# Reordered issue of the GLU and S5-branch stage, with earlier preparation of the HGRN branch operands

A Trainium2 kernel in Tile, reviewed for correctness before it was run.

## The reference

~~~python
import math
import jax, jax.numpy as jnp
from jax import lax
import numpy as np
D_MODEL = 1024
BATCH = 1
SEQ = 512
DEPTH = 1
DEC_BATCH = 8
DEC_SEQ = 4
PAST_LEN = 4096
PAGE_SIZE = 128
S5_GROUP = 16
S5_WIDTH = D_MODEL // 2
S5_GROUPS = S5_WIDTH // S5_GROUP
S5_STATE = 64
S5_DT_MIN = 0.001
S5_DT_MAX = 0.1
HG_HEADS = 8
HG_DK = D_MODEL // HG_HEADS
HG_DV = D_MODEL // HG_HEADS
HG_KEY_WIDTH = HG_HEADS * HG_DK
HG_VAL_WIDTH = HG_HEADS * HG_DV
HG_CHUNK = 32
D_FF = 4 * D_MODEL
IN_COLS = S5_WIDTH + 2 * HG_KEY_WIDTH + 2 * HG_VAL_WIDTH + 2 * D_MODEL
SPLIT_POINTS = [S5_WIDTH,
                S5_WIDTH + HG_KEY_WIDTH,
                S5_WIDTH + 2 * HG_KEY_WIDTH,
                S5_WIDTH + 2 * HG_KEY_WIDTH + HG_VAL_WIDTH,
                S5_WIDTH + 2 * HG_KEY_WIDTH + 2 * HG_VAL_WIDTH,
                S5_WIDTH + 2 * HG_KEY_WIDTH + 2 * HG_VAL_WIDTH + D_MODEL]
NORM_EPS = 1e-6
kernel_name = "s5_hgrn2_gated_parallel_decoder_step"
f32 = jnp.float32
def rms_norm(x, g):
    xf = x.astype(f32)
    y = xf * lax.rsqrt(jnp.mean(xf * xf, axis=-1, keepdims=True) + NORM_EPS)
    return (y * g.astype(f32)).astype(x.dtype)
def s5_discretise(a_re, a_im, log_dt, b_re, b_im):
    dt = jnp.exp(log_dt)[:, None]
    mag = jnp.exp(dt * a_re)
    ab_re = mag * jnp.cos(dt * a_im)
    ab_im = mag * jnp.sin(dt * a_im)
    den = a_re * a_re + a_im * a_im
    nr = ab_re - 1.0
    ni = ab_im
    coef_re = (nr * a_re + ni * a_im) / den
    coef_im = (ni * a_re - nr * a_im) / den
    bb_re = coef_re[..., None] * b_re - coef_im[..., None] * b_im
    bb_im = coef_re[..., None] * b_im + coef_im[..., None] * b_re
    return ab_re, ab_im, bb_re, bb_im
def s5_combine(e1, e2):
    a1r, a1i, b1r, b1i = e1
    a2r, a2i, b2r, b2i = e2
    ar = a1r * a2r - a1i * a2i
    ai = a1r * a2i + a1i * a2r
    br = a2r * b1r - a2i * b1i + b2r
    bi = a2r * b1i + a2i * b1r + b2i
    return (ar, ai, br, bi)
def s5_mixer(u, h0_re, h0_im, a_re, a_im, log_dt, b_re, b_im, c_re, c_im, d, w_glu, b_glu):
    bsz, L, _ = u.shape
    uf = u.astype(f32)
    ug = uf.reshape(bsz, L, S5_GROUPS, S5_GROUP)
    ab_re, ab_im, bb_re, bb_im = s5_discretise(a_re.astype(f32), a_im.astype(f32), log_dt.astype(f32),
                                               b_re.astype(f32), b_im.astype(f32))
    bu_re = jnp.einsum('gnc,blgc->blgn', bb_re, ug)
    bu_im = jnp.einsum('gnc,blgc->blgn', bb_im, ug)
    shp = (bsz, L, S5_GROUPS, S5_STATE)
    elems = (jnp.broadcast_to(ab_re, shp), jnp.broadcast_to(ab_im, shp), bu_re, bu_im)
    pr, pi, sr, si = lax.associative_scan(s5_combine, elems, axis=1)
    h0r = h0_re.astype(f32)[:, None]
    h0i = h0_im.astype(f32)[:, None]
    h_re = pr * h0r - pi * h0i + sr
    h_im = pr * h0i + pi * h0r + si
    y = (jnp.einsum('gcn,blgn->blgc', c_re.astype(f32), h_re)
         - jnp.einsum('gcn,blgn->blgc', c_im.astype(f32), h_im))
    y = y.reshape(bsz, L, S5_WIDTH) + d.astype(f32) * uf
    y = jax.nn.gelu(y)
    y = y * jax.nn.sigmoid(y @ w_glu.astype(f32) + b_glu.astype(f32))
    return y.astype(u.dtype), h_re[:, -1], h_im[:, -1]
def hgrn2_mixer(q_raw, f_raw, i_raw, g_raw, s0, lb, norm_g):
    bsz, L, _ = q_raw.shape
    C = math.gcd(L, HG_CHUNK)
    nc = L // C
    q = jax.nn.silu(q_raw.astype(f32))
    f = lb.astype(f32) + (1.0 - lb.astype(f32)) * jax.nn.sigmoid(f_raw.astype(f32))
    log_f = jnp.log(f)
    k = 1.0 - f
    v = i_raw.astype(f32)
    def to_chunks(t, width):
        return jnp.moveaxis(t.reshape(bsz, nc, C, HG_HEADS, width), 1, 0)
    xs = (to_chunks(q, HG_DK), to_chunks(k, HG_DK), to_chunks(v, HG_DV), to_chunks(log_f, HG_DK))
    causal = jnp.tril(jnp.ones((C, C), dtype=bool))
    def chunk_step(S, chunk):
        qc, kc, vc, lfc = chunk
        b = jnp.cumsum(lfc, axis=1)
        o_inter = jnp.einsum('bthk,bhkv->bthv', qc * jnp.exp(b), S)
        diff = b[:, :, None] - b[:, None, :]
        decay = jnp.exp(jnp.where(causal[None, :, :, None, None], diff, -jnp.inf))
        scores = jnp.einsum('bthk,bshk,btshk->btsh', qc, kc, decay)
        o_intra = jnp.einsum('btsh,bshv->bthv', scores, vc)
        b_last = b[:, -1]
        S_new = (jnp.exp(b_last)[..., None] * S
                 + jnp.einsum('bshk,bshv->bhkv', kc * jnp.exp(b_last[:, None] - b), vc))
        return S_new, o_inter + o_intra
    S_fin, o = lax.scan(chunk_step, s0.astype(f32), xs)
    o = jnp.moveaxis(o, 0, 1).reshape(bsz, L, HG_HEADS, HG_DV)
    o = o * lax.rsqrt(jnp.mean(o * o, axis=-1, keepdims=True) + NORM_EPS) * norm_g.astype(f32)
    o = o * jax.nn.silu(g_raw.astype(f32).reshape(bsz, L, HG_HEADS, HG_DV))
    return o.reshape(bsz, L, HG_VAL_WIDTH).astype(q_raw.dtype), S_fin
def trunk_layer(x, s5_h0_re, s5_h0_im, hg_s0, lb,
                norm_mix_pre, norm_mix_post, norm_mlp_pre, norm_mlp_post, w_in, b_in,
                s5_a_re, s5_a_im, s5_log_dt, s5_b_re, s5_b_im, s5_c_re, s5_c_im, s5_d, s5_w_glu, s5_b_glu,
                hg_norm, w_br_s5, w_br_hg, w_out, w_up, w_down):
    h = rms_norm(x, norm_mix_pre)
    proj = h @ w_in + b_in
    u, q, f, i, g, gate_s5, gate_hg = jnp.split(proj, SPLIT_POINTS, axis=-1)
    y_s5, s5_re, s5_im = s5_mixer(u, s5_h0_re, s5_h0_im, s5_a_re, s5_a_im, s5_log_dt,
                                  s5_b_re, s5_b_im, s5_c_re, s5_c_im, s5_d, s5_w_glu, s5_b_glu)
    y_hg, hg_s = hgrn2_mixer(q, f, i, g, hg_s0, lb, hg_norm)
    merged = jax.nn.sigmoid(gate_s5) * (y_s5 @ w_br_s5) + jax.nn.sigmoid(gate_hg) * (y_hg @ w_br_hg)
    x = x + rms_norm(merged @ w_out, norm_mix_post)
    h2 = rms_norm(x, norm_mlp_pre)
    m = jnp.square(jax.nn.relu(h2 @ w_up)) @ w_down
    x = x + rms_norm(m, norm_mlp_post)
    return x, s5_re, s5_im, hg_s
def setup_inputs(seed: int = 0) -> dict:
    key = jax.random.key(seed)
    ks = jax.random.split(key, 32)
    nrm = lambda k, shp, s: jax.random.normal(k, shp, f32) * s
    n_idx = jnp.arange(S5_STATE, dtype=f32)
    a_re = -0.5 + nrm(ks[10], (DEPTH, S5_GROUPS, S5_STATE), 0.01)
    a_im = math.pi * n_idx[None, None, :] + nrm(ks[11], (DEPTH, S5_GROUPS, S5_STATE), 0.01)
    log_dt = jax.random.uniform(ks[12], (DEPTH, S5_GROUPS), f32,
                                math.log(S5_DT_MIN), math.log(S5_DT_MAX))
    return {
        "x_prompt": nrm(ks[0], (BATCH, SEQ, D_MODEL), 1.0),
        "x_sample": nrm(ks[1], (DEC_BATCH, DEC_SEQ, D_MODEL), 1.0),
        "state_s5_re": nrm(ks[2], (DEPTH, DEC_BATCH, S5_GROUPS, S5_STATE), 0.3),
        "state_s5_im": nrm(ks[3], (DEPTH, DEC_BATCH, S5_GROUPS, S5_STATE), 0.3),
        "state_hg": nrm(ks[4], (DEPTH, DEC_BATCH, HG_HEADS, HG_DK, HG_DV), 0.3),
        "norm_mix_pre": 1.0 + nrm(ks[5], (DEPTH, D_MODEL), 0.02),
        "norm_mix_post": 1.0 + nrm(ks[6], (DEPTH, D_MODEL), 0.02),
        "norm_mlp_pre": 1.0 + nrm(ks[7], (DEPTH, D_MODEL), 0.02),
        "norm_mlp_post": 1.0 + nrm(ks[8], (DEPTH, D_MODEL), 0.02),
        "w_in": nrm(ks[9], (DEPTH, D_MODEL, IN_COLS), D_MODEL ** -0.5),
        "b_in": nrm(ks[13], (DEPTH, IN_COLS), 0.01),
        "s5_a_re": a_re,
        "s5_a_im": a_im,
        "s5_log_dt": log_dt,
        "s5_b_re": nrm(ks[14], (DEPTH, S5_GROUPS, S5_STATE, S5_GROUP), S5_GROUP ** -0.5),
        "s5_b_im": nrm(ks[15], (DEPTH, S5_GROUPS, S5_STATE, S5_GROUP), S5_GROUP ** -0.5),
        "s5_c_re": nrm(ks[16], (DEPTH, S5_GROUPS, S5_GROUP, S5_STATE), S5_STATE ** -0.5),
        "s5_c_im": nrm(ks[17], (DEPTH, S5_GROUPS, S5_GROUP, S5_STATE), S5_STATE ** -0.5),
        "s5_d": nrm(ks[18], (DEPTH, S5_WIDTH), 0.5),
        "s5_w_glu": nrm(ks[19], (DEPTH, S5_WIDTH, S5_WIDTH), S5_WIDTH ** -0.5),
        "s5_b_glu": nrm(ks[20], (DEPTH, S5_WIDTH), 0.01),
        "hg_lb_logits": nrm(ks[21], (DEPTH + 1, HG_KEY_WIDTH), 0.1),
        "hg_norm": 1.0 + nrm(ks[22], (DEPTH, HG_DV), 0.02),
        "w_br_s5": nrm(ks[23], (DEPTH, S5_WIDTH, D_MODEL), S5_WIDTH ** -0.5),
        "w_br_hg": nrm(ks[24], (DEPTH, HG_VAL_WIDTH, D_MODEL), HG_VAL_WIDTH ** -0.5),
        "w_out": nrm(ks[25], (DEPTH, D_MODEL, D_MODEL), D_MODEL ** -0.5),
        "w_up": nrm(ks[26], (DEPTH, D_MODEL, D_FF), D_MODEL ** -0.5),
        "w_down": nrm(ks[27], (DEPTH, D_FF, D_MODEL), D_FF ** -0.5),
    }
def reference(x_prompt, x_sample, state_s5_re, state_s5_im, state_hg,
              norm_mix_pre, norm_mix_post, norm_mlp_pre, norm_mlp_post, w_in, b_in,
              s5_a_re, s5_a_im, s5_log_dt, s5_b_re, s5_b_im, s5_c_re, s5_c_im, s5_d, s5_w_glu, s5_b_glu,
              hg_lb_logits, hg_norm, w_br_s5, w_br_hg, w_out, w_up, w_down):
    lb_all = jnp.cumsum(jax.nn.softmax(hg_lb_logits.astype(f32), axis=0), axis=0)
    xp, xs = x_prompt, x_sample
    p_re, p_im, p_hg, s_re, s_im, s_hg = [], [], [], [], [], []
    for l in range(DEPTH):
        w = (norm_mix_pre[l], norm_mix_post[l], norm_mlp_pre[l], norm_mlp_post[l], w_in[l], b_in[l],
             s5_a_re[l], s5_a_im[l], s5_log_dt[l], s5_b_re[l], s5_b_im[l], s5_c_re[l], s5_c_im[l],
             s5_d[l], s5_w_glu[l], s5_b_glu[l], hg_norm[l], w_br_s5[l], w_br_hg[l], w_out[l],
             w_up[l], w_down[l])
        bsz = xp.shape[0]
        xp, r, im, hg = trunk_layer(xp,
                                    jnp.zeros((bsz, S5_GROUPS, S5_STATE), f32),
                                    jnp.zeros((bsz, S5_GROUPS, S5_STATE), f32),
                                    jnp.zeros((bsz, HG_HEADS, HG_DK, HG_DV), f32),
                                    lb_all[l], *w)
        p_re.append(r); p_im.append(im); p_hg.append(hg)
        xs, r, im, hg = trunk_layer(xs, state_s5_re[l], state_s5_im[l], state_hg[l], lb_all[l], *w)
        s_re.append(r); s_im.append(im); s_hg.append(hg)
    return (xp, xs, jnp.stack(p_re), jnp.stack(p_im), jnp.stack(p_hg),
            jnp.stack(s_re), jnp.stack(s_im), jnp.stack(s_hg))
_first_inputs = setup_inputs
def setup_inputs(seed=0):
    import zlib
    import numpy as np
    out = dict(_first_inputs(seed))
    spreads = {}
    factors = {}
    for name, (base, spread) in spreads.items():
        noise = np.random.default_rng([zlib.crc32(name.encode()), seed]).standard_normal(out[name].shape)
        drawn = base * np.exp(spread * noise) if base else spread * noise
        out[name] = __import__('jax').numpy.asarray(drawn.astype(out[name].dtype))
    for name, factor in factors.items():
        out[name] = (out[name] * factor).astype(out[name].dtype)
    return out
_narrow_inputs = setup_inputs
def setup_inputs(seed=0):
    out = dict(_narrow_inputs(seed))
    wider = {'norm_mix_post': 4.11,
     'norm_mlp_pre': 4.8,
     'norm_mlp_post': 5.77,
     's5_a_re': 4.55,
     's5_b_glu': 12.0,
     'hg_norm': 5.18}
    for name, times in wider.items():
        mean = out[name].mean()
        out[name] = (mean + times * (out[name] - mean)).astype(out[name].dtype)
    return out
_drawn_inputs = setup_inputs
def setup_inputs(seed=0):
    import zlib
    import numpy as np
    out = dict(_drawn_inputs(seed))
    spreads = {}
    factors = {'s5_b_glu': 4.379}
    for name, (base, spread) in spreads.items():
        noise = np.random.default_rng([zlib.crc32(name.encode()), seed]).standard_normal(out[name].shape)
        drawn = base * np.exp(spread * noise) if base else spread * noise
        out[name] = __import__('jax').numpy.asarray(drawn.astype(out[name].dtype))
    for name, factor in factors.items():
        out[name] = (out[name] * factor).astype(out[name].dtype)
    return out
~~~

## The kernel before

This version passed the check below.

Parts that the change does not touch are left out, as marked.

~~~python
from contextlib import ExitStack
import numpy as np
import concourse.bass as bass
import concourse.tile as tile
from concourse import mybir
from concourse._compat import with_exitstack
F32 = mybir.dt.float32
F32R = mybir.dt.float32r
I32 = mybir.dt.int32
U8 = mybir.dt.uint8
AF = mybir.ActivationFunctionType
ALU = mybir.AluOpType
ET = mybir.EngineType
PSUM = bass.MemoryType.PSUM
DRAM = bass.MemoryType.DRAM
P = 128
NT = 544
HT = 272
NP_ = 512
NS = 32
EPS = 1e-6
WAHEAD, EAHEAD = 100, 50
# ... lines 23 to 25 left out
MAGIC = 12582912.0
INV_PI = 0.3183098861837907
PI_A = 3.140625
PI_B = 9.67502593994140625e-4
PI_C = 1.509957990978376432e-7
EXP_C = [1.0 / 5040, 1.0 / 720, 1.0 / 120, 1.0 / 24, 1.0 / 6, 0.5, 1.0]
SIN_C = [1.0 / 6227020800, -1.0 / 39916800, 1.0 / 362880, -1.0 / 5040, 1.0 / 120, -1.0 / 6]
COS_C = [-1.0 / 87178291200, 1.0 / 479001600, -1.0 / 3628800, 1.0 / 40320, -1.0 / 720, 1.0 / 24, -0.5]
# ... lines 34 to 36 left out
def layer(ctx, tc, a, o):
    nc = tc.nc
    V, S, G = nc.vector, nc.scalar, nc.gpsimd
    mm = nc.tensor.matmul
    cp = ctx.enter_context(tc.tile_pool(name="const", bufs=1))
    wts = ExitStack()
    wp = wts.enter_context(tc.tile_pool(name="wts", bufs=2, side="right"))
    big = ctx.enter_context(tc.tile_pool(name="big", bufs=1))
    kept = ExitStack()
    kp = kept.enter_context(tc.tile_pool(name="s5keep", bufs=1))
    dp = ctx.enter_context(tc.tile_pool(name="dram", bufs=1, space=DRAM))
    psd = ctx.enter_context(tc.tile_pool(name="psd", bufs=2, space=PSUM))
    pss = ctx.enter_context(tc.tile_pool(name="pss", bufs=4, space=PSUM))
    def const(name, dt=F32, q=None):
        src = a[name]
        t = cp.tile(list(src.shape), dt, tag=name, name=name)
        (q or nc.scalar).dma_start(out=t, in_=src)
        return t
    def scratch(name):
        return pss.tile([P, 512], F32, tag="s", name=name)
# ... lines 57 to 65 left out
    MUL, ADD, SUB = ALU.mult, ALU.add, ALU.subtract
    def weights(src, name, res=None, ahead=WAHEAD):
# ... lines 68 to 74 left out
        with tc.high_priority(offset=ahead):
            wt = wp.tile([P, n], F32, tag="wt", name=f"wt_{name}", bufs=3)
            nc.sync.dma_start(out=wt, in_=src)
            wh = (res or wp).tile([P, n], F32R, tag="wh", name=f"wh_{name}")
            wl = (res or wp).tile([P, n], F32R, tag="wl", name=f"wl_{name}")
# ... lines 80 to 83 left out
    def halves(x):
        return [x[:, 0:HT], x[:, HT:NT]]
    def dense(ps, wh, wl, xs, first=True, last=True):
        n = len(xs)
        for k, (xh, xl) in enumerate(xs):
            c = slice(k * P, (k + 1) * P)
            f, l = first and k == 0, last and k == n - 1
            for w, x, st, sp in ((wh, xh, f, False), (wh, xl, False, False), (wl, xh, False, l)):
                for i in range(2):
                    mm(ps[:, i, 0:int(np.prod(x[i].shape[1:]))], lhsT=w[:, c], rhs=x[i], start=st, stop=sp)
    def dense_half(ps, ws, xs, hf, ks=None):
        n = len(xs)
        for k in range(n) if ks is None else ks:
# ... lines 97 to 101 left out
    def dense_tile(name):
        return psd.tile([P, 2, 512], F32, tag="d", name=name)
    def split(hi, lo, src):
        S.copy(hi, src)
        tt(lo, src, hi.bitcast(F32), SUB)
# ... lines 107 to 114 left out
    eps_t = cp.tile([P, 1], F32, tag="eps", name="eps_t")
    V.memset(eps_t, EPS)
    eps_h = cp.tile([P, 1], F32, tag="epsh", name="eps_h")
    eps_v = cp.tile([P, 1], F32, tag="epsv", name="eps_v")
    V.memset(eps_v, (8 * EPS) ** 0.5 * EPS)
    zero_t = cp.tile([P, 1], F32, tag="zero", name="zero_t")
    V.memset(zero_t, 0.0)
    scr1 = cp.tile([P, 1], F32, tag="scr1", name="scr1")
    V.memset(eps_h, -0.5 * EPS)
    def pair_k(name, n=8, tags="h", pool=None):
        return [tuple((pool or big).tile([P, NT], F32R, tag=f"{tags}{p}{k}", name=f"{name}{p}{k}") for p in "hl")
# ... lines 126 to 140 left out
    def exp_steps(dst, src, pool, name):
        w = src.shape[1]
        xc, n, r, p = (pool.tile([P, 32], F32, tag=f"e{i}", name=f"e{i}_{name}", bufs=1)[:, 0:w] for i in range(4))
        e2 = pool.tile([P, w], I32, tag="e4", name=f"e4_{name}", bufs=1)
# ... lines 145 to 159 left out
    one_t = cp.tile([P, 1], F32, tag="one", name="one_t")
    V.memset(one_t, 1.0)
    masks = cp.tile([P, 5, 8, 16], U8, tag="masks", name="masks")
    dmask = cp.tile([P, 8, 32], U8, tag="dmask", name="dmask")
# ... lines 164 to 176 left out
    gp = hin.enter_context(tc.tile_pool(name="hin", bufs=2, reuse_waits="tile"))
    def group_tiles(g):
        return {n: gp.tile([P, 2, NT], F32, tag=n, name=f"{n}_{g}", bufs=3) for n in ("q", "f", "k", "v")}
    T0 = group_tiles(0)
    first = ExitStack()
    np0 = first.enter_context(tc.tile_pool(name="norm0", bufs=2, reuse_waits="tile", side="right"))
    up_ = first.enter_context(tc.tile_pool(name="uin", bufs=4, reuse_waits="tile", side="right"))
    x = [[gp.tile([P, 4, HT], F32, tag=n, name=f"x{hf}{n}", bufs=3) for n in t] for hf, t in enumerate(("qf", "kv"))]
    us = [gp.tile([P, 2 * NT], F32, tag=n, name=f"u{n}", bufs=3) for n in "qfkv"]
# ... lines 186 to 194 left out
    def squares0(hf, k):
        d = n0[hf]
        if k == 0:
            d["acc"] = np0.tile([P, 2, HT], F32, tag=f"acc{hf}", name=f"acc0_{hf}", bufs=1)
        d[k] = d["acc"] if k == 0 else np0.tile([P, 2, HT], F32, tag="sq", name=f"sq0_{hf}_{k}", bufs=3)
# ... lines 200 to 208 left out
    def rstd0(hf):
        d = n0[hf]
        d["r"] = np0.tile([P, HT], F32, tag="rstd", name=f"r0_{hf}")
        q2 = np0.tile([P, HT], F32, tag="rq2", name=f"rq2_n0_{hf}")
        rstd(d["r"], q2, d["ps"])
    def scaled(hf, *ks):
        for k in ks:
            t = n0[hf][f"t{k}"] = np0.tile([P, HT], F32, tag="t", name=f"t0_{hf}_{k}", bufs=4)
            stt(t, x[hf][k // 4][:, k % 4], gains[:, 0, k:k + 1], n0[hf]["r"], MUL, MUL)
        for k in ks:
            S.copy(hs_[k][0][:, hf * HT:hf * HT + HT], n0[hf][f"t{k}"])
    def rest0(hf, *ks):
        for k in ks:
            hi, lo = (z[:, hf * HT:hf * HT + HT] for z in hs_[k])
# ... lines 223 to 225 left out
    w_yhg = big.tile([P, 8 * NT], F32R, tag="yhg", name="w_yhg")
    def w_load(m):
        own = m in (3, 12)
        t = (up_ if own else wp).tile([P, 1024], F32, tag="wt", name=f"wt_in{m}", bufs=2 if own else 3)
        nc.sync.dma_start(out=t, in_=a["w_in"][m].rearrange("p a b -> p (a b)"))
        wraw[m] = t
        if m < 4:
            wu[m] = tuple(up_.tile([P, 1024], F32R, tag=f"w{p}", name=f"w{p}_in{m}") for p in "hl")
# ... lines 234 to 242 left out
    u_d = dp.tile([8, 16, 32, 80], F32, tag="u_d", name="u_d")
# ... lines 244 to 246 left out
    ups = {}
    def u_part(m, hf, *ks):
        if 0 in ks:
            ups[m, hf] = dense_tile(f"ps_u{m}_{hf}")
# ... lines 251 to 260 left out
    lb = cp.tile([P, 8], F32, tag="lb", name="lb")
    lb1 = cp.tile([P, 8], F32, tag="lb1", name="lb1")
    le = np0.tile([P, 2, 8], F32, tag="le", name="le", bufs=1)
    mx = np0.tile([P, 8], F32, tag="mx", name="mx", bufs=1)
# ... lines 265 to 279 left out
    def forget_out(hf):
        for i in range(2):
            sg = gp.tile([P, 2, HT], F32, tag="sg", name=f"sg{12 + i}_{hf}")[:, 0]
# ... lines 283 to 288 left out
    warm = np0.tile([P, 512], F32, tag="warm", name="warm", bufs=1)
# ... lines 290 to 363 left out
    yhg = big.tile([P, 8, NT], F32, tag="yhg", name="yhg")
    def inproj(m):
# ... lines 366 to 368 left out
        return ps
    def dense_steps(ps, wh, wl, xs):
        for k in range(8):
            c = slice(k * P, (k + 1) * P)
# ... lines 373 to 392 left out
    def hgrn_in(g, gp):
        T = group_tiles(g) if g else T0
        def forget(i):
# ... lines 396 to 398 left out
            with tc.high_priority(offset=EAHEAD):
                sg = gp.tile([P, 2, HT], F32, tag="sg", name=f"sg{m}")
# ... lines 401 to 404 left out
        def query(i):
            m = 4 + 2 * g + i
            ps = yield from inproj(m)
            with tc.high_priority(offset=EAHEAD):
                sg = gp.tile([P, 2, HT], F32, tag="sg", name=f"sg{m}")
# ... lines 410 to 421 left out
    def hgrn_gate(h, gp):
        m = 28 + h
        ps = yield from inproj(m)
        sg = gp.tile([P, 2, HT], F32, tag="sg", name=f"sg{m}")
# ... lines 426 to 430 left out
    def hgrn_core(g, T, hp, scT, scS, qm):
# ... lines 432 to 434 left out
        qp = hp.tile([P, 2, NT], F32, tag="qp", name=f"qp{g}", bufs=2)
        tots = [f.rearrange("p d t -> p (d t)")]
        for L in range(7):
            n = NT >> (L + 1) if L < 2 else NP_ >> (L + 1)
            t = hp.tile([P, 2, n], F32, tag=f"tot{L}", name=f"tot{L}_{g}", bufs=2)
# ... lines 440 to 446 left out
        vt = hp.tile([P, 2, 4, P], F32, tag="vt", name=f"vt{g}")
        kt2 = hp.tile([P, 2, 4, P], F32, tag="kt2", name=f"kt2{g}")
# ... lines 449 to 455 left out
        ob = hp.tile([P, 2, NS], F32, tag="ob", name=f"ob{g}")
        vs = hp.tile([NS, 2, P], F32, tag="vs", name=f"vs{g}")
        vk = hp.tile([P, 2, 2, P], F32R, tag="vk", name=f"vk{g}")
# ... lines 459 to 467 left out
        def sample_tokens():
            rep = hp.tile([P, 2, 2, 4, NS], F32, tag="rep", name=f"rep{g}")
# ... lines 470 to 476 left out
            S.copy(vk, pt)
            for j, c in ((0, slice(32, 64)), (0, slice(96, 128)), (1, slice(64, 128))):
                tt(vk[c, j], pt[c, j], vk[c, j].bitcast(F32), SUB)
        so = {}
        def sample_state(i):
            h = 2 * g + i
            s0 = hp.tile([P, 8, P], F32, tag="s0", name=f"s0_{h}", bufs=2)
# ... lines 484 to 486 left out
            for b in range(8):
                r = slice(32 * (b % 4), 32 * (b % 4) + 32)
                mm(pst[r], lhsT=qm[:, i, 32 * b:32 * b + 32], rhs=s0[:, b], start=(b < 4), stop=(b >= 4))
            so[i] = hp.tile([P, P], F32, tag="so", name=f"so_{h}", bufs=2)
# ... lines 491 to 503 left out
        for i in range(2):
            for w in range(4):
                for y in range(4):
                    c = slice(w * P + 32 * y, w * P + 32 * y + 32)
                    mm(pd[32 * y:32 * y + 32, 4 * i + w], lhsT=k[:, i, c], rhs=q[:, i, c], start=True, stop=True)
            mm(pS[:, i, 32:64], lhsT=k[:, i, NP_:NT], rhs=q[:, i, NP_:NT], start=True, stop=True)
        for y in range(4):
            r = slice(32 * y, 32 * y + 32)
            V.copy_predicated(sc[r].rearrange("p d (w t) -> p (d w) t", w=4)[:, :, r], dmask[r], pd[r])
        for L in range(7):
# ... lines 514 to 516 left out
            pq = scratch(f"psL_{g}_{L}")[:, 0:4 * sq].rearrange("p (x t) -> p x t", x=8)
            up = lambda c0, c1, i: qp[:, i, c0:c1].rearrange("p (n two h) -> p n two h", two=2, h=h)[:, :, 1]
            for i in range(2):
                for w in range(4):
# ... lines 521 to 552 left out
            if L < 5:
                for y in range(4):
                    r = slice(32 * y, 32 * y + 32)
                    V.copy_predicated(blocks(sc[r], h)[:, :, y, :, 1],
                                      masks[r, L].rearrange("p x (n h) -> p x n h", h=h),
                                      pq[r].rearrange("p x (n h) -> p x n h", h=h))
            else:
                for y in range(P // sq):
                    r = slice(sq * y, sq * y + h)
                    S.copy(sc[r].rearrange("p d (w t) -> p (d w) t", w=4)[:, :, sq * y + h:sq * y + 2 * h], pq[r])
        q, dec = qp, tots[7]
        tokens(k, kt2)
        fill.run(FK)
        st = hp.tile([P, 2, 4, P], F32, tag="st", name=f"st{g}")
# ... lines 567 to 577 left out
        n3 = hp.tile([P, 3, 8], F32, tag="n3", name=f"n3_{g}")
        n4 = hp.tile([P, 3, 2, NS], F32, tag="n4", name=f"n4_{g}")
        PO = []
        for i in range(2):
            po = scratch(f"psO_{g}_{i}").rearrange("p (w c) -> p w c", w=4)
            PO.append(po)
            for w in range(4):
                c = slice(w * P, (w + 1) * P)
                mm(po[:, w], lhsT=sc[:, i, c], rhs=vt[:, i, w], start=True, stop=(w == 0))
                if w:
# ... lines 588 to 591 left out
        ts(ms, ssq, -0.5 / P, MUL, -0.5 * EPS, ADD)
        S.activation(ssq, ssq, AF.Abs_reciprocal_sqrt, bias=eps_t, scale=1.0 / P)
        S.activation(n4[:, 0], ob, AF.Square)
        ps = scratch(f"psn_hg{g}")[:, 0:2 * NS]
        mm(ps, lhsT=ones, rhs=n4[:, 0].rearrange("p d t -> p (d t)"), start=True, stop=True)
        ps = ps.rearrange("p (d t) -> p d t", d=2)
        S.activation(n4[:, 2], ps, AF.Abs_reciprocal_sqrt, bias=eps_t, scale=1.0 / P)
        S.activation(n4[:, 1], ps, AF.Identity, bias=eps_h, scale=-0.5 / P)
        S.activation(r2, ssq, AF.Square)
        S.activation(n4[:, 0], n4[:, 2], AF.Square)
        for ms_, r_, r2_ in ((ms, ssq, r2), (n4[:, 1], n4[:, 2], n4[:, 0])):
            tt(r2_, ms_, r2_, MUL)
            stt(r_, r2_, 1.5, r_, ADD, MUL)
        for i in range(2):
            for w in range(4):
                S.activation(ot[:, i, w], PO[i][:, w], AF.Copy, scale=ssq[:, 4 * i + w:4 * i + w + 1])
        ys = yhg[:, 2 * g:2 * g + 2].rearrange("p d (a b) -> p d a b", a=2)
        rv, ov_ = (z.rearrange("p d (a b) -> p d a b", a=2) for z in (n4[:, 2], ob))
        for i in range(2):
            stt(ys[:, i, :, 256:HT], ov_[:, i], hgn, rv[:, i], MUL, MUL)
        for i in range(2):
            for c in range(2):
                fill.run(FN)
                vm = hp.tile([P, 4, P], F32R, tag="vm", name=f"vm_{g}_{i}_{c}", bufs=2)
# ... lines 616 to 628 left out
    y_d = dp.tile([8, 16, 32, 72], F32, tag="y_d", name="y_d")
# ... lines 630 to 642 left out
    pt_d = dp.tile([2, P, 2, 8, P], F32, tag="pt_d", name="pt_d")
    q_d = dp.tile([2, P, 2, 8, P], F32, tag="q_d", name="q_d")
    tab_d = dp.tile([2, P, 2, 8, 64], F32, tag="tab_d", name="tab_d")
    def small(name, pool):
        return pool.tile([P, 16], F32, tag=name, name=name)
    def s5_parameters(sp):
        par = sp.tile([P, 3, 16], F32, tag="par", name="par")
        h0 = kp.tile([P, 2, 16, 8], F32, tag="h0", name="h0")
# ... lines 651 to 655 left out
        ex = kp.tile([P, 2, 16], F32, tag="ex", name="ex")
# ... lines 657 to 661 left out
        co, si = (kp.tile([P, 7, 16], F32, tag=x_, name=x_) for x_ in ("co", "si"))
        th, n, r, r2, p, sgn = (sp.tile([P, 7, 16], F32, tag=x_, name=x_) for x_ in ("th", "n", "r", "r2", "p", "sgn"))
# ... lines 664 to 681 left out
        A = [(small(f"a{k}r", kp), small(f"a{k}i", kp)) for k in range(3)]
# ... lines 683 to 697 left out
    def s5_tables(sp, keep):
        A, rot, cr, ci = (keep[n] for n in ("A", "rot", "cr", "ci"))
        sb = sp.tile([P, 2, 16, 16], F32, tag="sb", name="sb")
        scc = sp.tile([P, 2, 16, 16], F32, tag="sc", name="sc")
        dsk = sp.tile([P, 512], F32, tag="dsk", name="dsk")
        dm = sp.tile([P, 16], F32, tag="dm", name="dm")
# ... lines 704 to 706 left out
        ncim = sp.tile([P, 16, 16], F32, tag="ncim", name="ncim")
        S.mul(ncim, scc[:, 1], -1.0)
        W = lambda name, shape, tag=None: sp.tile([P] + shape, F32, tag=tag or name, name=name)
# ... lines 710 to 728 left out
        for cb, src in ((CBr, scc[:, 0]), (CBi, ncim)):
            G.memset(cb, 0.0)
            for i in range(2):
                c = slice(64 * i, 64 * i + 64)
                S.copy(cb[c, :, i], src[c])
        fill.run(F1)
        T7 = kp.tile([P, 2, 16, 16], F32, tag="T7", name="T7")
# ... lines 736 to 754 left out
        for i, e in enumerate((Er, Ei)):
            for c in range(4):
# ... lines 757 to 761 left out
                pb = sp.tile([P, 4, P], F32, tag="pb", name=f"pb_{i}_{c}", bufs=4)
                S.copy(pb, pt)
                nc.sync.dma_start(out=pt_d[c // 2, :, i, 4 * (c % 2):4 * (c % 2) + 4], in_=pb)
        QR, QN = W("QR", [16, 128], tag="Er"), W("QN", [16, 128], tag="Ei")
# ... lines 766 to 775 left out
    def s5_late(sp, keep):
        T7, h0, A4, rho = (keep[n] for n in ("T7", "h0", "A4", "rho"))
        fre = sp.tile([P, 2, 8], F32, tag="fre", name="fre")
        fim = sp.tile([P, 2, 8], F32, tag="fim", name="fim")
        for hf in range(2):
            gs_ = slice(8 * hf, 8 * hf + 8)
            W = lambda name, shape, tag=None: sp.tile([P] + shape, F32, tag=tag or name, name=f"{name}_{hf}")
            U = W("U", [16, 80])
# ... lines 784 to 787 left out
            T = W("T", [8, 16, 16])
# ... lines 789 to 814 left out
            gr, gi = W("gr", [8, 64], tag="dS0"), W("gi", [8, 64], tag="dS1")
            fl = lambda z: z.rearrange("p a b -> p (a b)")
            for d_, g_ in ((dr, gr), (di, gi)):
                V.tensor_tensor_scan(out=fl(g_), data0=fl(rh), data1=fl(d_), initial=0.0, op0=MUL, op1=ADD)
# ... lines 819 to 822 left out
            HB_ = W("HB", [2, 8, 2, 72], tag="PT")
            HB = [HB_[:, i] for i in range(2)]
            for i, z in enumerate((dr, di)):
                G.memset(HB[i], 0.0)
                for x_ in range(2):
                    c = slice(64 * x_, 64 * x_ + 64)
                    S.copy(HB[i][c, :, x_, 1:64], z[c, :, 0:63])
                    S.copy(HB[i][c, :, x_, 64:72], h0[c, i, gs_])
# ... lines 831 to 833 left out
            for c in range(4):
# ... lines 835 to 837 left out
                for g_ in range(2):
# ... lines 839 to 842 left out
                    for x_ in range(2):
                        mm(py2[:, 72 * x_:72 * x_ + 72], lhsT=Tg[:, 2 * gp_ + x_].rearrange("p t c -> p (t c)"), rhs=U[:, 2 * gp_ + x_, 0:72],
                           start=False, stop=(x_ == 1))
                yv = ysb[:, 4 * c:4 * c + 4].rearrange("p a b -> p (a b)")
                sq = sp.tile([P, 288], F32, tag="gsq", name=f"gsq_{hf}_{c}", bufs=2)
                S.activation(sq, py, AF.Square)
                ts(sq, sq, 0.044715, MUL, 1.0, ADD)
                tt(sq, py, sq, MUL)
                S.activation(sq, sq, AF.Sigmoid, scale=1.5957691216057308)
                tt(yv, py, sq, MUL)
            if hf == 0:
                fill.run(FD)
# ... lines 855 to 857 left out
    def gate_tiles(i):
        t = [gp.tile([P, 2, NT], F32, tag=n, name=f"gate{i}_{n}", bufs=3) for n in ("q", "f", "k", "v")]
        t = [t[k // 2][:, k % 2] for k in range(8)]
        def tile_(k):
            m = 36 + 8 * i + k
            ps = yield from inproj(m)
            with tc.high_priority(offset=EAHEAD):
                S.activation(t[k].rearrange("p (a b) -> p a b", a=2), ps[:, :, 0:HT],
                             AF.Sigmoid, bias=b_in[:, m:m + 1])
        fill.add(*(tile_(k) for k in range(8)))
        return t
    sgate = [None, None]
    yx = []
    def br_hg(m):
        if m == 0:
            ys_ = pair_k("y")
            for k in range(8):
                split(*ys_[k], yhg[:, k])
            yx.extend(views(ys_))
        wh, wl = weights(a["w_br_hg"][m], f"bh{m}")
        ps = dense_tile(f"ps_bh{m}")
        yield from dense_steps(ps, wh, wl, yx)
        with tc.high_priority(offset=EAHEAD):
            gv = sgate[1][m].rearrange("p (a b) -> p a b", a=2)
            tt(gv, ps[:, :, 0:HT], gv, MUL)
    with tc.manual_schedule(engines={ET.PE}):
        T = [hgrn_in(g, gp) for g in range(3)]
        s5a = ExitStack()
        s5k = s5_parameters(s5a.enter_context(tc.tile_pool(name="s5a", bufs=1, reuse_waits="tile", side="right")))
        with tc.tile_pool(name="hcore", bufs=1, reuse_waits="tile", side="right") as hp:
            scT = [hp.tile([P, 2, NP_], F32, tag=f"scT{i}", name=f"scT{i}") for i in range(2)]
            scS = [hp.tile([NS, 2, NS], F32, tag=f"scS{i}", name=f"scS{i}") for i in range(2)]
            qm = hp.tile([P, 2, 8 * 36], F32, tag="qm", name="qm")
            for t in scT + scS + [qm]:
                G.memset(t, 0.0)
            for g in range(4):
# ... lines 894 to 897 left out
                elif g:
                    sgate[3 - g] = gate_tiles(3 - g)
                hgrn_core(g, T[g], hp, scT, scS, qm)
        s5a.close()
        fill.add(hgrn_gate(6, gp), hgrn_gate(7, gp))
        with tc.tile_pool(name="s5p", bufs=1, reuse_waits="tile", side="right") as sp:
# ... lines 904 to 906 left out
        with tc.tile_pool(name="s5", bufs=1, reuse_waits="tile") as sp:
            s5_late(sp, s5k)
        fill.run()
    if "dbg_yhg" in o:
        nc.sync.dma_start(out=o["dbg_yhg"], in_=yhg)
    ms_ = pair_k("m")
    with tc.tile_pool(name="glu", bufs=1, reuse_waits="tile") as lp:
        yt = lp.tile([P, 4, 576], F32, tag="yt", name="yt")
        for k in range(4):
            nc.gpsimd.dma_start(out=yt[:, k].rearrange("p (t x) -> p t x", t=8),
                                in_=y_d.rearrange("t c g x -> c g t x")[4 * k:4 * k + 4]
                                .rearrange("c g t x -> (c g) t x"))
        zh = lp.tile([P, 4, 576], F32R, tag="zh", name="zh")
        zl = lp.tile([P, 4, 576], F32R, tag="zl", name="zl")
        for k in range(4):
            split(zh[:, k], zl[:, k], yt[:, k])
        sv = lambda z: [z[:, 0:288], z[:, 288:576].rearrange("p (t x) -> p t x", t=4)[:, :, 0:64]]
        zx = [(sv(zh[:, k]), sv(zl[:, k])) for k in range(4)]
        b_glu = lp.tile([P, 4], F32, tag="b_glu", name="b_glu")
        nc.gpsimd.dma_start(out=b_glu, in_=a["b_glu"])
        sh = lp.tile([P, 4, NT], F32R, tag="sh", name="sh")
        sl = lp.tile([P, 4, NT], F32R, tag="sl", name="sl")
        for mc in range(2):
            wh, wl = weights(a["w_glu"][mc], f"gl{mc}")
            for i in range(2):
                m = 2 * mc + i
                ps = dense_tile(f"ps_gl{m}")
                dense(ps, wh[:, 512 * i:512 * i + 512], wl[:, 512 * i:512 * i + 512], zx)
                with tc.high_priority(offset=EAHEAD):
                    sg = lp.tile([P, 8, 72], F32, tag="sgl", name=f"sgl{m}", bufs=2)
                    S.activation(sg[:, 0:4].rearrange("p t x -> p (t x)"), ps[:, 0, 0:288], AF.Sigmoid,
                                 bias=b_glu[:, m:m + 1])
                    S.activation(sg[:, 4:8, 0:64], ps[:, 1, 0:256].rearrange("p (t x) -> p t x", t=4), AF.Sigmoid,
                                 bias=b_glu[:, m:m + 1])
                    yn = lp.tile([P, 2, HT], F32, tag="yn", name=f"yn{m}", bufs=2)
                    yv = yt[:, m].rearrange("p (t x) -> p t x", t=8)
                    pv = lambda z: z[:, :, 0:64].rearrange("p t (h j) -> p h j t", h=2)
                    sv2 = lambda z: z[:, 0:4, 64:72].rearrange("p t (h j) -> p h j t", h=2)
                    tt(yn[:, :, 0:256].rearrange("p h (j t) -> p h j t", t=8), pv(yv), pv(sg), MUL)
                    tt(yn[:, :, 256:HT].rearrange("p h (j t) -> p h j t", t=4), sv2(yv), sv2(sg), MUL)
                    split(sh[:, m], sl[:, m], yn.rearrange("p a b -> p (a b)"))
        sx = [(halves(sh[:, k]), halves(sl[:, k])) for k in range(4)]
        if "dbg_ys5" in o:
            nc.sync.dma_start(out=o["dbg_ys5"], in_=sh.bitcast(F32))
        for mc in range(4):
            wh, wl = weights(a["w_br_s5"][mc], f"bs{mc}")
            for i in range(2):
                m = 2 * mc + i
                ps = dense_tile(f"ps_bs{m}")
                dense(ps, wh[:, 512 * i:512 * i + 512], wl[:, 512 * i:512 * i + 512], sx)
                with tc.high_priority(offset=EAHEAD):
                    gt = sgate[0][m]
                    gv = gt.rearrange("p (a b) -> p a b", a=2)
                    tt(gv, ps[:, :, 0:HT], gv, MUL)
                    tt(gt, gt, sgate[1][m], ADD)
                    split(*ms_[m], gt)
    hin.close()
    kept.close()
    S.activation(scr1, ms_[7][0][:, 0:1], AF.Abs_reciprocal_sqrt, scale=0.0, bias=one_t)
    mx_ = views(ms_)
    x1 = big.tile([P, 8, NT], F32, tag="yhg", name="x1")
    for hf in range(2):
        nc.gpsimd.dma_start(out=x1[:, :, hf * HT:(hf + 1) * HT], in_=a["x"][hf])
    mp = ctx.enter_context(tc.tile_pool(name="mlp", bufs=1, reuse_waits="tile"))
    ov = mp.tile([P, 8, NT], F32, tag="ov", name="ov")
    hb = {(hf, kh): tuple(mp.tile([P, 4, HT], F32R, tag=f"b{p}{hf}{kh}", name=f"b{p}{hf}{kh}") for p in "hl")
          for hf in range(2) for kh in range(2)}
    h2x = [tuple([hb[hf, k // 4][j][:, k % 4] for hf in range(2)] for j in range(2)) for k in range(8)]
    x1_d = dp.tile([P, 8, NT], F32, tag="x1_d", name="x1_d")
    HF = [slice(0, HT), slice(HT, NT)]
    early = []
    def squares(acc, ps, name, first):
        if first:
            S.activation(acc, ps, AF.Square)
        else:
            sq = early[0].tile([P, 2, HT], F32, tag="sq", name=f"sq_{name}", bufs=2)
# ... lines 983 to 985 left out
    with tc.tile_pool(name="res", bufs=5, reuse_waits="tile") as rp:
        early.append(rp)
        acc = rp.tile([P, 2, NT], F32, tag="acc", name="acc1", bufs=1)
        acc_h = acc.rearrange("p a (h b) -> p a h b", h=2)
        NF = 4
        for m in range(NF):
            wh, wl = weights(a["w_out"][m], f"o{m}")
            ps = dense_tile(f"ps_o{m}")
            dense(ps, wh, wl, mx_)
            with tc.high_priority(offset=EAHEAD):
                S.activation(ov[:, m].rearrange("p (a b) -> p a b", a=2), ps[:, :, 0:HT], AF.Copy,
                             scale=gains[:, 1, m:m + 1])
                squares(acc_h[:, 0], ps[:, :, 0:HT], f"o{m}", m == 0)
        wo = [weights(a["w_out"][m], f"o{m}", rp) for m in range(NF, 8)]
        wu = [weights(a["w_up"][k], f"u{k}", rp if k > 1 else None) for k in range(3)]
        e8 = mp.tile([P, 2, HT], F32, tag="e8", name="e8")
        ah_ = pair_k("a0")
        ma = ov
        def out_half(hf):
            for m in range(NF, 8, 2):
                ps = dense_tile(f"ps_o{m}_{hf}")
                dense_half(ps, wo[m - NF:m - NF + 2], mx_, hf)
                with tc.high_priority(offset=1000):
                    for i in range(2):
                        S.activation(ov[:, m + i, HF[hf]], ps[:, i, 0:HT], AF.Copy, scale=gains[:, 1, m + i:m + i + 1])
                    sq = rp.tile([P, 2, HT], F32, tag="sqo", name=f"sq_o{m}_{hf}", bufs=2)
# ... lines 1012 to 1014 left out
        def norm1(hf):
            r = rp.tile([P, HT], F32, tag="r1", name=f"r1_{hf}", bufs=1)
            q2 = rp.tile([P, HT], F32, tag="rq2", name=f"rq2_n1_{hf}", bufs=1)
            ps = scratch(f"psn_n1_{hf}")[:, 0:HT]
            mm(ps, lhsT=ones, rhs=acc[:, 0, HF[hf]], start=True, stop=True)
            with tc.high_priority(offset=2 * EAHEAD):
                rstd(r, q2, ps)
            with tc.high_priority(offset=2 * EAHEAD):
                for k in range(0, 8, 2):
                    ok, xk = ov[:, k:k + 2, HF[hf]], x1[:, k:k + 2, HF[hf]]
                    tt(ok, ok, r.unsqueeze(1).to_broadcast([P, 2, HT]), MUL)
                    tt(xk, xk, ok, ADD)
                    for i in range(2):
                        S.activation(ok[:, i], xk[:, i], AF.Copy, scale=gains[:, 2, k + i:k + i + 1])
                    split(*(z[:, k % 4:k % 4 + 2] for z in hb[hf, k // 4]), ok)
        def up_half(k, hf):
            ps = dense_tile(f"ps_u{k}_{hf}")
            dense_half(ps, wu[k:k + 2], h2x, hf)
            with tc.high_priority(offset=EAHEAD):
                act_out(ps, [tuple(z[:, HF[hf]] for z in ah_[k + i]) for i in range(2)], f"u{k}_{hf}")
        def act_out(ps, dst, n):
            t = rp.tile([P, 2, HT], F32, tag="t", name=f"t_{n}", bufs=2)
# ... lines 1037 to 1041 left out
        def act_full(ps, k, n):
            t = rp.tile([P, 2, HT], F32, tag="t", name=f"t_{n}", bufs=2)
            S.activation(t, ps[:, :, 0:HT], AF.Relu)
            tt(t, t, t, MUL)
            split(*ah_[k], t.rearrange("p a b -> p (a b)"))
        def mean_square(hf):
            ac2 = rp.tile([P, 2, HT], F32, tag="ac2", name=f"ac2_{hf}", bufs=1)
# ... lines 1049 to 1052 left out
            mm(ps, lhsT=ones, rhs=ac2[:, 0], start=True, stop=True)
            S.activation(e8[:, hf], ps, AF.Square, scale=(8 * EPS) ** 0.5 / 1024, bias=eps_v)
        out_half(0)
        norm1(0)
        out_half(1)
        wu.append(weights(a["w_up"][3], "u3", rp, 0))
        up_half(0, 0)
        norm1(1)
        up_half(2, 0)
        wu += [weights(a["w_up"][k], f"u{k}", rp, 0) for k in (4, 5)]
        up_half(4, 0)
        for k in range(0, 6, 2):
            up_half(k, 1)
        for k in (6, 7):
            mean_square(k - 6)
            wh, wl = weights(a["w_up"][k], f"u{k}")
            ps = dense_tile(f"ps_u{k}")
            dense(ps, wh, wl, h2x)
            with tc.high_priority(offset=EAHEAD):
                act_full(ps, k, f"u{k}")
        nc.gpsimd.dma_start(out=x1_d, in_=x1)
        ax = views(ah_)
        first_d = []
        for m in range(2):
            wh, wl = weights(a["w_down"][0, m], f"d0_{m}")
            first_d.append(dense_tile(f"ps_d0_{m}"))
            dense(first_d[m], wh, wl, ax)
    wts.close()
    with tc.tile_pool(name="up", bufs=1, reuse_waits="tile") as up:
        flat = lambda z: z.rearrange("p a b -> p (a b)")
        def raw(src, name):
            t = up.tile([P, 1088], F32, tag="wt", name=f"wt_{name}", bufs=6)
# ... lines 1085 to 1089 left out
        def cut(t, name, n="w"):
            h = up.tile([P, t.shape[1]], F32R, tag=f"{n}h", name=f"wh_{name}", bufs=4 if n == "w" else 1)
            S.copy(h, t)
            return t, h
        def rest(t, h, name, n="w"):
            l = up.tile([P, t.shape[1]], F32R, tag=f"{n}l", name=f"wl_{name}", bufs=4 if n == "w" else 1)
            tt(l, t, h.bitcast(F32), SUB)
            return h, l
        RW, W = {}, {}
# ... lines 1099 to 1109 left out
        def load_b(q):
            t = RW["B", q] = up.tile([P, 512], F32, tag="bt", name=f"bt_{q}", bufs=2)
# ... lines 1112 to 1120 left out
        X, Y, Z, CP, R = {}, {}, {}, {}, {}
        def product(ps, n, q, half, b, first, last):
            h, l = (w[:, 512 * half:512 * half + 512] for w in W[n, q])
            bh, bl = b
            for k in range(4):
                c = slice(k * P, (k + 1) * P)
                for j, (w, x_) in enumerate(((h, bh), (h, bl), (l, bh))):
                    mm(ps, lhsT=w[:, c], rhs=x_[:, k], start=(first and k == 0 and j == 0), stop=(k == 3 and j == 2), skip_group_check=True)
        def P1(q):
            X[q] = dense_tile(f"ps_u{q}")[:, 0, 0:HT]
            product(X[q], "A", q, 0, hb[0, 0], True, False)
        def P2(q):
# ... lines 1133 to 1145 left out
        def keep(n, q):
            c = CP[n, q] = up.tile([P, HT], F32, tag=n, name=f"{n}_{q}", bufs=2 if n == "c1" else 1)
            S.copy(c, X[q])
        def res(q):
            R[q] = up.tile([P, 2, NT], F32, tag="t", name=f"t_{q}", bufs=2)
# ... lines 1151 to 1154 left out
        def c22(q):
            tt(R[q][:, 1, HT:NT], CP["u3", q], Y[q], ADD)
        ak = lambda q, i: ah_[(2 * q + i) % 8]
        def row0(q):
            stt(R[q][:, 0], R[q][:, 0], 0.0, R[q][:, 0], ALU.max, MUL)
# ... lines 1160 to 1168 left out
        D = {}
# ... lines 1170 to 1176 left out
        PD = {}
        def d_part(c, m, *ks):
            if 0 in ks:
                PD[c, m] = dense_tile(f"ps_d{c}_{m}")
            wh, wl = D[c, m] if c < 3 else (z[:, 512 * (m % 2):512 * (m % 2) + 512] for z in D[c, m // 2])
            last = 7 if c < 3 else 3
            for k in ks:
                dense(PD[c, m], wh[:, k * P:k * P + P], wl[:, k * P:k * P + P], ax[k:k + 1],
                      first=(k == 0), last=(k == last))
        def d_out(c, m):
            ps, mv = PD[c, m], ma[:, m].rearrange("p (a b) -> p a b", a=2)
# ... lines 1188 to 1192 left out
        with tc.manual_schedule(engines={ET.PE, ET.Activation, ET.DVE, ET.SP, ET.Pool}):
# ... lines 1194 to 1199 left out
            tf = {n: up.tile([P, 4, HT], F32, tag="t", name=f"tf{n}", bufs=2) for n in (1, 2)}
# ... lines 1201 to 1206 left out
            d_out(0, 0)
            split(*tb[3], tf[3])
            t4 = big.tile([P, 2, 4, HT], F32R, tag="yhg", name="t4")
            tb[4] = (t4[:, 0], t4[:, 1])
            d_out(0, 1)
            split(*tb[4], tf[4])
            for n in (1, 2):
                tb[n] = tuple(up.tile([P, 4, HT], F32R, tag=f"t{n}{p}", name=f"t{n}{p}") for p in "hl")
            for c in range(3):
                ms = range(2 if c == 0 else 0, 8)
                q = 4 * c + 4
                nxt = {3: [lambda: load_a(q), lambda: load_s12(q), lambda: load_s34(q), lambda: load_b(q)],
                       5: [lambda: add_s(q), lambda: hi("A", q), lambda: lo("A", q), lambda: load_a(q + 1)],
                       6: [lambda: hi("S12", q), lambda: lo("S12", q), lambda: load_s12(q + 1)],
                       7: [lambda: hi("B", q), lambda: lo("B", q), lambda: load_s34(q + 1), lambda: load_b(q + 1)]}
                for m in ms:
                    if m + 2 < 8 and not (c == 0 and m + 2 < 4):
# ... lines 1224 to 1237 left out
                    if c == 0 and m < 4:
                        split(*tb[m - 1], tf[m - 1])
                    d_out(c, m)
                P1(q)
# ... lines 1242 to 1318 left out
            w47 = big.tile([P, 4, 2, 512], F32R, tag="yhg", name="wd47")
            for m in range(8):
                t = mp.tile([P, 2, 512], F32R, tag=f"bl{m // 2}{m % 2}", name=f"wd{m}") if m < 4 else w47[:, m - 4]
                wd.append((t[:, 0], t[:, 1]))
            wt = {}
            for m in range(8):
# ... lines 1325 to 1334 left out
                if m % 2:
                    for i in range(2):
                        split(*wd[m - 1 + i], wt[j][:, 512 * i:512 * i + 512])
                if m:
                    d_out(3, m)
                if m > 3:
                    hf, kh = divmod(m - 4, 2)
                    xr[hf, kh] = mp.tile([P, 4, HT], F32, tag=f"bh{hf}{kh}", name=f"xr{hf}{kh}")
                    nc.sync.dma_start(out=xr[hf, kh], in_=x1_d[:, 4 * kh:4 * kh + 4, HF[hf]])
    ep = ctx.enter_context(tc.tile_pool(name="end", bufs=1, reuse_waits="tile"))
    rs, ps3, eps_, esq = [], [], {}, {}
    def e_part(m, hf, *ks):
        if 0 in ks:
            eps_[m, hf] = dense_tile(f"ps_e{m}_{hf}")
        dense_half(eps_[m, hf], wd[m:m + 2], ax[4:8], hf, ks)
    eps_[6, 1] = {}
    def e_one(m, i):
        eps_[m, 1][i] = scratch(f"ps_e{m + i}_1")
        for k in range(4):
            xh, xl = ax[4 + k]
            c = slice(k * P, (k + 1) * P)
            for n, (w, x_) in enumerate(((0, xh), (0, xl), (1, xh))):
                mm(eps_[m, 1][i][:, 0:HT], lhsT=wd[m + i][w][:, c], rhs=x_[1], start=(k + n == 0), stop=(k + n == 5))
    def e_out(m, hf, *js):
        mv = ma[:, m:m + 2, HF[hf]]
        if 0 in js:
            esq[m, hf] = ep.tile([P, 2, HT], F32, tag="sq", name=f"sq_e{m}_{hf}", bufs=2)
# ... lines 1362 to 1377 left out
    def e_rstd(hf):
        r = ep.tile([P, HT], F32, tag=f"r{hf + 1}", name=f"r3_{hf}")
        q2 = ep.tile([P, HT], F32, tag="rq2", name=f"rq2_3_{hf}")
# ... lines 1381 to 1450 left out
def lay_out(I):
# ... lines 1452 to 1470 left out
    d["bmask"] = np.tile(np.repeat(np.eye(8, dtype=np.float32), 4, axis=0), (4, 1))
    d["fold"] = np.tile(np.eye(32, dtype=np.float32), (4, 1))
# ... lines 1473 to 1492 left out
OUTS = {"y": (2, P, 8, HT), "hg_p": (8, P, P), "hg_s": (8, P, 8, P), "s5_p": (P, 2, 16), "s5_s": (P, 2, 16, 8)}
# ... lines 1494 to 1502 left out
def kernel(**inputs):
# ... lines 1504 to 1507 left out
    a = {k: nc.dram_tensor(f"in_{k}", v.shape, mybir.dt.from_np(v.dtype), kind="ExternalInput").ap()
         for k, v in arrays.items()}
    o = {k: nc.dram_tensor(f"out_{k}", s, F32, kind="ExternalOutput").ap() for k, s in OUTS.items()}
# ... lines 1511 to 1515 left out
~~~

## The change

The change aims to keep the tensor engine fed through the gated S5 output and the two branch projections. The hi/lo splits of `yhg` and the first `w_br_hg` weight chunk are moved up in priority, so that `br_hg(0)` finds its operands ready. The GLU and `w_br_s5` loops are rewritten as matmul and epilogue pieces under a manual Activation order, with each weight chunk prepared before the epilogues that would otherwise delay its copy. The first S5-branch pair contracts k = 0..2 for both output tiles before touching k = 3, so that the PE works while the last GLU tile is still being finished.

~~~diff
--- before.py
+++ after.py
@@ -870,12 +870,13 @@
     yx = []
     def br_hg(m):
         if m == 0:
             ys_ = pair_k("y")
-            for k in range(8):
-                split(*ys_[k], yhg[:, k])
+            with tc.high_priority(offset=400):
+                for k in range(8):
+                    split(*ys_[k], yhg[:, k])
             yx.extend(views(ys_))
-        wh, wl = weights(a["w_br_hg"][m], f"bh{m}")
+        wh, wl = weights(a["w_br_hg"][m], f"bh{m}", ahead=WAHEAD if m else 500)
         ps = dense_tile(f"ps_bh{m}")
         yield from dense_steps(ps, wh, wl, yx)
         with tc.high_priority(offset=EAHEAD):
             gv = sgate[1][m].rearrange("p (a b) -> p a b", a=2)
@@ -925,42 +926,55 @@
         b_glu = lp.tile([P, 4], F32, tag="b_glu", name="b_glu")
         nc.gpsimd.dma_start(out=b_glu, in_=a["b_glu"])
         sh = lp.tile([P, 4, NT], F32R, tag="sh", name="sh")
         sl = lp.tile([P, 4, NT], F32R, tag="sl", name="sl")
-        for mc in range(2):
-            wh, wl = weights(a["w_glu"][mc], f"gl{mc}")
-            for i in range(2):
-                m = 2 * mc + i
-                ps = dense_tile(f"ps_gl{m}")
-                dense(ps, wh[:, 512 * i:512 * i + 512], wl[:, 512 * i:512 * i + 512], zx)
-                with tc.high_priority(offset=EAHEAD):
-                    sg = lp.tile([P, 8, 72], F32, tag="sgl", name=f"sgl{m}", bufs=2)
-                    S.activation(sg[:, 0:4].rearrange("p t x -> p (t x)"), ps[:, 0, 0:288], AF.Sigmoid,
-                                 bias=b_glu[:, m:m + 1])
-                    S.activation(sg[:, 4:8, 0:64], ps[:, 1, 0:256].rearrange("p (t x) -> p t x", t=4), AF.Sigmoid,
-                                 bias=b_glu[:, m:m + 1])
-                    yn = lp.tile([P, 2, HT], F32, tag="yn", name=f"yn{m}", bufs=2)
-                    yv = yt[:, m].rearrange("p (t x) -> p t x", t=8)
-                    pv = lambda z: z[:, :, 0:64].rearrange("p t (h j) -> p h j t", h=2)
-                    sv2 = lambda z: z[:, 0:4, 64:72].rearrange("p t (h j) -> p h j t", h=2)
-                    tt(yn[:, :, 0:256].rearrange("p h (j t) -> p h j t", t=8), pv(yv), pv(sg), MUL)
-                    tt(yn[:, :, 256:HT].rearrange("p h (j t) -> p h j t", t=4), sv2(yv), sv2(sg), MUL)
-                    split(sh[:, m], sl[:, m], yn.rearrange("p a b -> p (a b)"))
+        def gl_out(m, ps):
+            with tc.high_priority(offset=EAHEAD):
+                sg = lp.tile([P, 8, 72], F32, tag="sgl", name=f"sgl{m}", bufs=2)
+                S.activation(sg[:, 0:4].rearrange("p t x -> p (t x)"), ps[:, 0, 0:288], AF.Sigmoid,
+                             bias=b_glu[:, m:m + 1])
+                S.activation(sg[:, 4:8, 0:64], ps[:, 1, 0:256].rearrange("p (t x) -> p t x", t=4), AF.Sigmoid,
+                             bias=b_glu[:, m:m + 1])
+                yn = lp.tile([P, 2, HT], F32, tag="yn", name=f"yn{m}", bufs=2)
+                yv = yt[:, m].rearrange("p (t x) -> p t x", t=8)
+                pv = lambda z: z[:, :, 0:64].rearrange("p t (h j) -> p h j t", h=2)
+                sv2 = lambda z: z[:, 0:4, 64:72].rearrange("p t (h j) -> p h j t", h=2)
+                tt(yn[:, :, 0:256].rearrange("p h (j t) -> p h j t", t=8), pv(yv), pv(sg), MUL)
+                tt(yn[:, :, 256:HT].rearrange("p h (j t) -> p h j t", t=4), sv2(yv), sv2(sg), MUL)
+                split(sh[:, m], sl[:, m], yn.rearrange("p a b -> p (a b)"))
         sx = [(halves(sh[:, k]), halves(sl[:, k])) for k in range(4)]
         if "dbg_ys5" in o:
             nc.sync.dma_start(out=o["dbg_ys5"], in_=sh.bitcast(F32))
-        for mc in range(4):
-            wh, wl = weights(a["w_br_s5"][mc], f"bs{mc}")
-            for i in range(2):
-                m = 2 * mc + i
-                ps = dense_tile(f"ps_bs{m}")
-                dense(ps, wh[:, 512 * i:512 * i + 512], wl[:, 512 * i:512 * i + 512], sx)
-                with tc.high_priority(offset=EAHEAD):
-                    gt = sgate[0][m]
-                    gv = gt.rearrange("p (a b) -> p a b", a=2)
-                    tt(gv, ps[:, :, 0:HT], gv, MUL)
-                    tt(gt, gt, sgate[1][m], ADD)
-                    split(*ms_[m], gt)
+        def bs_out(m, ps):
+            with tc.high_priority(offset=EAHEAD):
+                gt = sgate[0][m]
+                gv = gt.rearrange("p (a b) -> p a b", a=2)
+                tt(gv, ps[:, :, 0:HT], gv, MUL)
+                tt(gt, gt, sgate[1][m], ADD)
+                split(*ms_[m], gt)
+        wb = {}
+        with tc.manual_schedule(engines={ET.Activation}):
+            wg = [weights(a["w_glu"][mc], f"gl{mc}") for mc in range(2)]
+            for m in range(4):
+                c = slice(512 * (m % 2), 512 * (m % 2) + 512)
+                ps = dense_tile(f"ps_gl{m}")
+                dense(ps, wg[m // 2][0][:, c], wg[m // 2][1][:, c], zx)
+                gl_out(m, ps)
+                if m == 1:
+                    wb[0] = weights(a["w_br_s5"][0], "bs0")
+            wb[1] = weights(a["w_br_s5"][1], "bs1")
+            for mc in range(4):
+                wh, wl = wb[mc]
+                ps = [dense_tile(f"ps_bs{2 * mc + i}") for i in range(2)]
+                for ks in ((range(3), (3,)) if mc == 0 else (range(4),)):
+                    for i in range(2):
+                        for k in ks:
+                            c = slice(512 * i + k * P, 512 * i + k * P + P)
+                            dense(ps[i], wh[:, c], wl[:, c], sx[k:k + 1], first=(k == 0), last=(k == 3))
+                if mc < 2:
+                    wb[mc + 2] = weights(a["w_br_s5"][mc + 2], f"bs{mc + 2}")
+                for i in range(2):
+                    bs_out(2 * mc + i, ps[i])
     hin.close()
     kept.close()
     S.activation(scr1, ms_[7][0][:, 0:1], AF.Abs_reciprocal_sqrt, scale=0.0, bias=one_t)
     mx_ = views(ms_)
~~~

## The check

The check is the build for the chip, then a run in the instruction-level simulator with its race detector on. The run must end, and the outputs must be finite and agree with the reference within bounds. The ways it can end:

A. it passes
B. a data race: two accesses to the same memory (SBUF, PSUM or DRAM) that nothing orders, a PSUM bank conflict among them
C. a semaphore race: a wait that different increments can meet, or an increment or clear that is not ordered with a wait and can change what the wait sees
D. deadlock or hang: instructions wait on each other for ever, whether the build finds the cycle, the simulator stops, or the run times out
E. NaN or inf turns up in an output or on the way
F. wrong values: finite, but they differ from the reference by more than the check allows
G. a read of memory that was never written or still holds another tile's data, or an access out of bounds
H. the build refuses the kernel: no space, an operand or instruction that the hardware rules do not allow, or a check of the builder such as low-precision accumulation
I. the chip stops the program with an error

## The review, before the run

**Weight slots (`wh`, `wl`: two each; `wt`: three).** The code order is gl0, gl1, bs0, bs1, bs2, bs3.
- bs0 reuses gl0's slot. gl0 is last read by the dense of m = 1, and `wb[0]` is made after `gl_out(1)`.
- bs1 reuses gl1's slot, last read at m = 3. `wb[1]` comes after that loop.
- bs2 reuses bs0's slot and is made after all of mc = 0's matmuls. bs3 reuses bs1's slot, after mc = 1's.

No weight tile is requested before the last reader of the slot it needs appears in the code. The later `o0` chunk queues behind bs3 in the same tag.

**PSUM slots (`psd`, two tiles of two banks).** gl0/gl1 take A/B, gl2/gl3 A/B, bs0/bs1 A/B, and so on. Each reuse follows `gl_out` or `bs_out` of the previous holder. mc = 0 holds A and B while k = 3 waits for `gl_out(3)`. That epilogue reads gl3's tile, which had to be released before bs1 was first written, so there is no cycle.

**Manual Activation order.** The sequence is gl0 and gl1 weights, out0, out1, bs0 weights, out2, out3, bs1 weights, bs2 weights, bs_out 0/1, bs3 weights, bs_out 2/3, then 4 to 7. Assuming the hidden tail of `weights` converts `wh` on ACT, each conversion waits only for a DMA and for matmuls whose inputs come earlier in this list. The bs2 copy stands before `bs_out(0)`. It needs bs0 and bs1 matmuls to finish, and they need only `gl_out(3)` and existing PSUM slots. PE, DVE and SP stay free, and program order is itself a valid schedule.

**Accumulation groups.** `dense(..., sx[k:k+1], first=(k == 0), last=(k == 3))` resets the local k to 0. `start` therefore fires only at global k = 0, and `stop` only on the `wl*xh` term at k = 3. The interleaved groups bs0 and bs1 lie in different tiles, hence different banks. The Trainium skill's page "PSUM — Partial Sum Buffer" limits the clearing of written-bits to one bank, so neither start disturbs the other.

**Indices.** `slice(512 * i + k * P, ... + P)` followed by `w[:, 0:128]` inside `dense` selects the same columns as the old 512-wide slice at chunk k. `wg[m // 2]` with `512 * (m % 2)` matches the old mc/i pairing. The term order within each output is unchanged, so the numerics are unchanged.

**Views before writes.** `sx` is now built before `sh` and `sl` are written, but it holds only access patterns. Each matmul on `sx[k]` is emitted after `gl_out(k)`, so the dependency is seen. The `dbg_ys5` DMA now stands before the writes and would read unwritten memory. `OUTS` has no such name, so it is not built.

**Early `yhg` splits.** The `y` pair reuses the `h` tags with one slot each. The copies still wait for the last projection matmul on each old `h` tile and for the gated writes to `yhg`. The offset of 400 alters choice among ready instructions, not these dependencies. `ms_` later waits for `y`, whose matmuls precede the GLU stage in code.

**`ahead=500` for bh0.** It advances one weight load, but first writes in `wt`, `wh` and `wl` keep code order, so it cannot take a slot from an earlier projection chunk.

**Space and scratch.** No tag gains a buffer or size. `sgl` and `yn` keep two buffers, with the same written and read regions.

**Least trust.** The weakest place is the new `manual_schedule(engines={ET.Activation})` wrapped around instructions that also carry `high_priority`. The visible manual blocks show no such mix on the ordered engine. A builder objection or a slot deadlock would start there, but the traced order gives no cycle.

Chances: A 85, B 3, C 1, D 5, E 1, F 1, G 1, H 3, I 0.

Forecast: A

## The result

The version passed the check. It also gave the right result on a Trainium2 chip.

## Which parts matter

Each of these was run through the same check:

- the change without its part at lines 874 to 877 (from `for k in range(8):`) of the kernel before: passed the check
- the change without its part at lines 951 to 962 (from `for mc in range(4):`) of the kernel before: was refused by the build ("  line 1507, in kernel: with tile.TileContext(nc) as tc:")

## Why

The riskiest place is the new `with tc.manual_schedule(engines={ET.Activation}):`. It fixes the order in which ScalarE takes its work while slots are still being recycled. The order is both gl weights, outputs 0 and 1, bs0 weights, outputs 2 and 3, bs1 and bs2 weights, bs outputs 0 and 1, bs3 weights, and then bs outputs 2 to 7.

Of the slots that recycle under that order (`wt`, `sgl`, `yn` and the `h` slots that `ms_` takes recycle too), two kinds tie ScalarE to the matmuls inside the manual block. The first is the `wh`/`wl` slots, two each. bs0 takes gl0's slot, bs1 gl1's, bs2 bs0's and bs3 bs1's. Each request stands after the matmuls that last read the slot, for instance `wb[mc + 2] = weights(...)` after the `ks` loops. The second is the two `psd` tiles. The tiles for m = 2 and 3 wait only for `gl_out(0)` and `gl_out(1)`, and those of the first bs pair wait only for `gl_out(2)` and `gl_out(3)`. The tiles of each later bs pair wait for the `bs_out` calls of the pair before. In each case the outputs waited for stand earlier in the ScalarE order than the entries that need those matmuls, so no entry waits on a later one for these slots.

A small slip would change that. Suppose both `wb[0]` and `wb[1]` were prepared, in that order, before `gl_out(1, ps)`. The bs1 copy (waiter) would come before the sigmoids on gl1's tile (holder) on ScalarE. The copy needs gl1's weight slot, so it needs the m = 3 matmuls. Those need the PSUM tile that the sigmoids have yet to read, which is a cycle. This was not run, and it supposes that the left-out tail of `weights` copies on ScalarE.

The split contraction keeps its numbers through `first=(k == 0), last=(k == 3)`. `dense` receives one-element lists, so its own `k` is always 0, and the arguments alone decide where a group opens and closes. With the default `first=True`, every call would start again and discard the earlier chunks. This was not run. The bs0 and bs1 groups are interleaved but sit in different tiles, hence different banks. The Trainium skill's page "PSUM — Partial Sum Buffer" says that a first matmul clears written-bits only in its own bank.

The columns are unchanged. `slice(512 * i + k * P, 512 * i + k * P + P)` is chunk k of the old 512-wide slice, and the three terms keep their order.

`sx` is now formed before anything writes `sh` and `sl`. That is harmless because it holds views only, and the loop traces `gl_out(m, ps)` for all four m before any matmul reads `sx`.

The run without the part at lines 951 to 962 was refused by the build. That part holds the only calls of `gl_out`. Without it the old bs loop stays, `gl_out` is defined but never called, and `sh` and `sl` have readers and no writer. This fits the refusal, but the one line of message shown, `with tile.TileContext(nc) as tc:`, gives no reason. The run shows that the rewrite cannot be split there. It does not show that the old matmul order was wrong or the new one necessary.

The run without the part at lines 874 to 877 passed. The earlier `yhg` splits and `ahead=WAHEAD if m else 500` are therefore not needed for correctness, and the manual block does not lean on them. With them in place the full version also passes, which agrees with their being priority changes that leave data dependencies alone.

The evidence leaves some points open. No run combines the early splits with the old GLU loops. No run removes only the manual block, and none shows how ScalarE treats `high_priority` inside it beyond the build accepting the mix. No timing is shown.

## On a chip

This version also gave the right result on a Trainium2 chip, so the stated result closes the question of values for that run. A simulator pass alone would leave open whether the new order keeps the tensor engine busier, and no timing is shown.

## The review in hindsight

The forecast was right. The step that decided it was listing the fixed ScalarE order and testing each entry against the slots it needs: "each conversion waits only for a DMA and for matmuls whose inputs come earlier in this list." Together with the count of two weight slots and two PSUM tiles, that gave good grounds against a deadlock, the failure that the review rated likeliest.

The review also checked that `dense` resets its local `k` on one-element lists, so that `first` and `last` carry the group boundaries. It checked that `sx` is only a set of views as well. It marked the ScalarE copy in `weights` as an assumption about left-out lines, which was proper.

Its least trusted place, `high_priority` inside a manual order on the same engine, caused no objection from the builder. Its claim that the early `yhg` work alters only choice among ready instructions agrees with both runs: the version passes with that part and without it.

## What to carry to other kernels

When a change fixes the issue order of one engine, write that order out and check for each entry that the slots and PSUM tiles it waits for, directly or through work on other engines, can be freed without any entry that stands later. When an accumulation is cut into several calls, check that the start and stop flags follow the whole contraction and that interleaved groups sit in different banks or in different quadrants of one bank. When a loop body becomes a function, check that every call is there and is traced before the readers of what it writes; here the half-applied rewrite, with the calls missing, was refused by the build.
